# A change to a kernel

A Trainium2 kernel in raw Bass. Each change is traced through the code before it is run; then its result is given, and at the end why.

## The inputs

From the reference program:

~~~python
D_MODEL = 1024
BATCH = 1
SEQ = 512
DEPTH = 1
D_MIX = D_MODEL
D_REC = D_MIX // 2
D_ATT = D_MIX - D_REC
N_LRU_BLOCKS = 8
LRU_BLOCK = D_REC // N_LRU_BLOCKS
LRU_C = 8.0
CONV_WIDTH = 4
HEAD_DIM = 64
N_HEADS = D_ATT // HEAD_DIM
DILATED_PATTERNS = ((128, 1), (512, 4), (2048, 16))
ROPE_THETA = 10000.0
NORM_EPS = 1e-6
NEG_INF = -1e30
D_IN_PROJ = 2 * D_REC + 4 * D_ATT
SPLIT_IDX = (D_REC, 2 * D_REC, 2 * D_REC + D_ATT, 2 * D_REC + 2 * D_ATT, 2 * D_REC + 3 * D_ATT)
DEPTH_2 = 2
GRID_W = 64
CTX_LEN = 256
Q_BLOCK = 128
EPS = 1e-6
N_MOD = 6
A_HEADS = D_MODEL // 256
A_VDIM = 2 * HEAD_DIM
B_HEADS = D_MODEL // 128
B_KV_HEADS = B_HEADS // 4
B_GROUP = B_HEADS // B_KV_HEADS
A_Q = A_HEADS * 2 * HEAD_DIM
A_K = A_HEADS * 2 * HEAD_DIM
A_V = A_HEADS * A_VDIM
B_Q = B_HEADS * HEAD_DIM
B_K = B_KV_HEADS * HEAD_DIM
B_V = B_KV_HEADS * HEAD_DIM
EVEN_SPLITS = [A_Q, A_Q + A_K, A_Q + A_K + A_V, A_Q + A_K + A_V + B_Q, A_Q + A_K + A_V + B_Q + B_K]
MLA_NOPE = 64
def setup_inputs(seed=0):
    out = dict(first_inputs(seed))
    for name, value in second_inputs(seed + 1).items():
        if name != "x":
            out[name + "_2"] = value
    return out
def setup_inputs(seed=0):
    import zlib
    import numpy as np
    out = dict(_drawn_inputs(seed))
    spreads = {}
    factors = {'conv_b': 4.05,
     'b_rg_a': 8.0,
     'b_rg_x': 8.0,
     'b_ada_2': 4.578,
     'norm_mix_2': 3.808,
     'a_qk_norm_2': 6.244,
     'diff_lambda_2': 4.528,
     'a_subln_2': 2.972,
     'b_qk_norm_2': 8.0,
     'mla_q_norm_2': 8.0,
     'mla_kv_norm_2': 5.1,
     'mla_qk_norm_2': 8.0}
    for name, (base, spread) in spreads.items():
        noise = np.random.default_rng([zlib.crc32(name.encode()), seed]).standard_normal(out[name].shape)
        drawn = base * np.exp(spread * noise) if base else spread * noise
        out[name] = __import__('jax').numpy.asarray(drawn.astype(out[name].dtype))
    for name, factor in factors.items():
        out[name] = (out[name] * factor).astype(out[name].dtype)
    return out
~~~

## The kernel

This version passes the check below. Parts that the changes do not touch are left out, as marked.

~~~python
from contextlib import ExitStack
import numpy as np
import concourse.bass as bass
from concourse import mybir
ALU = mybir.AluOpType
ACT = mybir.ActivationFunctionType
F32 = mybir.dt.float32
FR = mybir.dt.float32r
I32 = mybir.dt.int32
U32 = mybir.dt.uint32
AX = mybir.AxisListType.X
D = 1024
# ... lines 13 to 35 left out
def constants():
    ident = np.eye(128, dtype=np.float32)
# ... lines 38 to 47 left out
    def grid(dim):
# ... lines 49 to 51 left out
        row, col = (t // 64).astype(np.float32), (t % 64).astype(np.float32)
# ... lines 53 to 59 left out
class Counts:
    def __init__(self, nc, ctx, known):
        self.nc, self.ctx, self.known = nc, ctx, known
        self.sems, self.n, self.found, self.bank = {}, {}, {}, {}
# ... lines 64 to 67 left out
    def up(self, name, *key, by=1):
        n = self.n[name] = self.n.get(name, 0) + by
        self.found[(name, *key)] = n
        return self.sem(name), by
# ... lines 72 to 77 left out
class Engine:
    def __init__(self, name, engine, counts):
        self.name, self.e, self.c, self.seen = name, engine, counts, {}
    def up(self, name, *key, by=1):
        return self.c.up(name, *key, by=by)
    def read(self, *label):
        return self.c.sem(f"read{self.c.bank[label][0]}"), 1
    def bank_of(self, label):
        return self.c.bank[label][0]
    def wait_ge(self, name, *key):
        if name == "read":
            b, v = self.c.bank[key]
            name = f"read{b}"
        elif name == "full":
            name = f"full{self.c.bank[key][0]}"
            v = self.c.value(name, key)
        else:
            v = self.c.value(name, key)
        if self.seen.get(name, 0) < v:
            self.e.wait_ge(self.c.sem(name), v)
            self.seen[name] = v
class Banks:
    def __init__(self, engine, counts):
        self.e, self.c, self.n = engine, counts, {}
    def fill(self, b, *label):
        n = self.n.get(b, 0)
        if n and self.e.seen.get(f"read{b}", 0) < n:
            self.e.e.wait_ge(self.c.sem(f"read{b}"), n)
            self.e.seen[f"read{b}"] = n
        self.n[b] = n + 1
        self.c.bank[label] = (b, n + 1)
        return b
    def full(self, *label):
        return self.e.up(f"full{self.c.bank[label][0]}", *label)
def program(nc, T, out, known):
    ctx = ExitStack()
    with ctx:
        C = Counts(nc, ctx, known)
        v, s, g, pe, sp = nc.vector, nc.scalar, nc.gpsimd, nc.tensor, nc.sync
        V, S, G, P, Q = (Engine("V", v, C), Engine("S", s, C), Engine("G", g, C), Engine("P", pe, C),
                         Engine("Q", sp, C))
        K = Banks(P, C)
        arena = nc.sbuf_tensor("AR", [128, 207 * 256], F32)
        AR = arena.__enter__()
        arena.__exit__(None, None, None)
        RWX = [ctx.enter_context(nc.sbuf_tensor("RW3", [128, 4096], FR))]
        ctx.enter_context(nc.sbuf_tensor("gap0", [128, 71 * 256], F32))
        RX = ctx.enter_context(nc.sbuf_tensor("RX", [128, 3200], FR))
        RA = ctx.enter_context(nc.sbuf_tensor("RA", [128, 1664], FR))
        ctx.enter_context(nc.sbuf_tensor("gap1", [128, 40 * 256 - 4864], F32))
        RW = [ctx.enter_context(nc.sbuf_tensor(f"RW{i}", [128, 4096], FR)) for i in range(3)] + RWX
        PS = ctx.enter_context(nc.psum_tensor("PS", [128, 8, 512], F32))
        psf = PS[:].rearrange("p b n -> p (b n)")
        def bank(b):
            return PS[:, b, :]
        class Region:
            def __init__(self, kb, size):
                self.at, self.end = int(kb * 256), int((kb + size) * 256)
# ... lines 136 to 143 left out
        GB = [AR[:, (24 + 4 * i) * 256:(28 + 4 * i) * 256] for i in range(4)]
        MS = Region(40, 4)
        RB0, RB1 = (AR[:, (44 + 4 * i) * 256:(48 + 4 * i) * 256] for i in range(2))
        M = Region(52, 11)
        XN0, H0, F0 = 63 * 256, 87 * 256, 111 * 256
        SLOT = [AR[:, (175 + 16 * i) * 256:(191 + 16 * i) * 256] for i in range(2)]
        SLOT += [AR[:, (111 + 16 * i) * 256:(127 + 16 * i) * 256] for i in range(4)] + [AR[:, 16 * 256:32 * 256]]
        XN6 = AR[:, XN0:XN0 + 24 * 256].rearrange("p (j d) -> p j d", j=6)
# ... lines 152 to 163 left out
        ident, sel, mask, inv = M.take(128), M.take(384), M.take(512), M.take(32)
# ... lines 165 to 174 left out
        MC = {j: M.take(16).rearrange("p (k m) -> p k m", m=2) for j in (0, 1, 3, 4)}
        MG = {1: M.take(16).rearrange("p (k m) -> p k m", m=2), 4: M.take(16).rearrange("p (k m) -> p k m", m=2)}
# ... lines 177 to 245 left out
        def slot_freed(e, slot, key):
# ... lines 247 to 255 left out
            elif kind == "oute":
                e.wait_ge("full", "oute", key[1], 5)
            elif kind == "outo":
                e.wait_ge("full", "outo", key[1], 3)
# ... lines 260 to 266 stand in the diff
                e.wait_ge("used1", key)
        RS, SSQ = {}, {}
        def rstd_mem(tag, n, tmp=None):
            tmp = st(3 * n) if tmp is None else tmp
# ... lines 271 to 303 left out
                e.wait_ge("full", "adab", l, j, ada_groups(l, j)[-1][0], 1)
# ... lines 305 to 317 left out
        def pe_ada_mm(l, j, h, b, k0=0, k1=8):
# ... lines 319 to 400 left out
        NORM = {"n1": (X, XN6, 4, 0, -1, (0, 1)), "nc": (CX, XN6[:, 4:6, :], 2, 4, 0, (0, 1)),
# ... lines 402 to 438 left out
        def pe_hT(tag, behind=None):
# ... lines 440 to 458 left out
        def dve_hT(tag):
            sh, sc = MC[NORM[tag][5][0]], MG[NORM[tag][5][1]]
# ... lines 461 to 470 left out
        def act_hT(tag):
            sh, sc = MC[NORM[tag][5][0]], MG[NORM[tag][5][1]]
            mod_wait(S, tag)
            n = 0
            for c in range(8):
                for pi, (j0, nj, m_) in enumerate(HTP[tag]):
                    n += 1
                    if n % 2 == 0:
                        S.wait_ge("full", "hT", tag, c, pi)
                        s.activation(hT_of(tag)[:, c, 128 * j0:128 * (j0 + nj)],
                                     bank(S.bank_of(("hT", tag, c, pi)))[:, 0:128 * nj], ACT.Identity,
                                     bias=sh[:, c, m_:m_ + 1], scale=sc[:, c, m_:m_ + 1])\
# ... lines 483 to 490 stand in the diff
                rest, self.fill = list(fill), []
                for i in range(n):
# ... lines 493 to 498 stand in the diff
                        uses = qp_use[r_]
                        u["cell"] = QP[r_][len(uses) % 2]
                        u["cell_before"] = uses[-2] if len(uses) >= 2 else None
                        uses.append((tag, i))
        def pool_attn(A):
            for i, u in enumerate(A.units):
                r_ = u["row"]
                if u["cell_before"]:
                    G.wait_ge("full", "sc", *u["cell_before"])
# ... lines 508 to 543 stand in the diff
                    nn = u["nk"] // 128
                    b = K.fill(6 + (i // 2 if A.mixed else i) % 2, "pv", A.tag, i)
                    P.wait_ge("read", "tr", A.tag, i)
                    u["vready"](P)
                    ptc = A.Pt[i % len(A.Pt)]
                    for k in range(nn):
                        m = pe.matmul(bank(b)[:, 0:128], ptc[:, 128 * k:128 * k + 128], u["v"](k), start=(k == 0),
                                      stop=(k == nn - 1))
                    m.then_inc(*K.full("pv", A.tag, i))
                i = step - 4
# ... lines 554 to 556 left out
        def act_exp(A, i):
            u = A.units[i]
            nk, p0 = u["nk"], 2 * (i % 2)
            pc = A.Pb[i % len(A.Pb)]
            if i >= 4:
                if A.units[i - 4].get("skip"):
                    S.wait_ge("mix2", A.tag, i - 3)
# ... lines 564 to 570 stand in the diff
            ex.then_inc(*(S.up("exp", A.tag, i) if A.masked else S.read("sc", A.tag, i)))
        def act_attn(A, fill=None):
            n = len(A.units)
            for step in range(n + 4):
                i = step - 1
                if A.mixed and 0 <= i < n and A.units[i].get("mix"):
                    pc = A.Pb[i % len(A.Pb)]
                    S.wait_ge("mixr", A.tag, i)
                    S.wait_ge("read", "sc", A.tag, i)
                    s.activation(pc[:, 0:A.units[i]["nk"]], pc[:, 0:A.units[i]["nk"]], ACT.Copy,
                                 scale=A.rd[:, i % 8:i % 8 + 1]).then_inc(*S.up("mixs", A.tag, i))
                if step < n:
                    act_exp(A, step)
                i = step - 2
                if 0 <= i < n and i % 2 == 0 and not A.units[i].get("skip"):
                    nk = A.units[i]["nk"]
                    if i >= len(A.Pt):
                        S.wait_ge("full", "pv", A.tag, i - len(A.Pt))
                    S.wait_ge("full", "tr", A.tag, i)
                    s.copy(A.Pt[i % len(A.Pt)][:, 0:nk], psf[:, 2048:2048 + nk]).then_inc(*S.read("tr", A.tag, i))
                i = step - 4
                if 0 <= i < n:
                    for it in A.fill[i]:
                        fill(it)
        def dve_max(A, i):
            u = A.units[i]
            nk, p0 = u["nk"], 2 * (i % 2)
            nm = A.mx[:, i % 8:i % 8 + 1]
            sc_ = psf[:, 512 * p0:512 * p0 + nk]
            V.wait_ge("full", "sc", A.tag, i)
            if i >= 8:
                V.wait_ge("exp", A.tag, i - 8) if A.masked else V.wait_ge("read", "sc", A.tag, i - 8)
            if A.masked:
                if i >= 4:
                    V.wait_ge("full", "tr", A.tag, i - 4)
                v.tensor_tensor_reduce(out=A.Pb[i % len(A.Pb)][:, 0:nk], in0=sc_, in1=mask[:, u["moff"]:u["moff"] + nk],
                                       scale=1.0, scalar=-3e38, op0=ALU.add, op1=ALU.max, accum_out=nm)\
                    .then_inc(*V.read("sc", A.tag, i))
                V.wait_ge("read", "sc", A.tag, i)
                v.tensor_scalar(nm, nm, -1.0, None, ALU.mult).then_inc(*V.up("mx", A.tag, i))
            else:
                v.tensor_reduce(nm, sc_, AX, ALU.max, negate=True).then_inc(*V.up("mx", A.tag, i))
        def dve_mid(A, i):
            rd = A.rd[:, i % 8:i % 8 + 1]
# ... lines 615 to 620 left out
        def dve_attn(A, fill=None):
            n = len(A.units)
            for step in range(n + 4):
# ... lines 624 to 629 left out
                if odd:
                    nk = A.units[i]["nk"]
                    pc, p_ = A.Pb[i % len(A.Pb)], A.Pb[(i - 1) % len(A.Pb)]
# ... lines 633 to 638 left out
                if 0 <= i < n and i % 2 and not A.units[i].get("skip"):
                    nk = A.units[i]["nk"]
                    k = i - (len(A.Pt) if not A.mixed else 2 * len(A.Pt))
                    if not A.mixed and i >= len(A.Pt):
                        V.wait_ge("full", "pv", A.tag, i - len(A.Pt))
                    if A.mixed and i >= 2:
                        V.wait_ge("full", "pv", A.tag, i - 2)
                    V.wait_ge("full", "tr", A.tag, i)
                    v.tensor_copy(A.Pt[i % len(A.Pt)][:, 0:nk], psf[:, 2048:2048 + nk])\
                        .then_inc(*V.read("tr", A.tag, i))
                i = step - 3
                if 0 <= i < n and not A.units[i].get("skip"):
                    u = A.units[i]
                    b, vo, dv = V.bank_of(("pv", A.tag, i)), u.get("vo", 0), u["dv"]
                    V.wait_ge("full", "pv", A.tag, i)
                    if A.mixed:
                        v.tensor_copy(u["out"], bank(b)[:, vo:vo + dv]).then_inc(*V.read("pv", A.tag, i))
                    else:
                        V.wait_ge("rd", A.tag, i)
                        v.tensor_scalar(u["out"], bank(b)[:, vo:vo + dv], A.rd[:, i % 8:i % 8 + 1], None, ALU.mult)\
                            .then_inc(*V.read("pv", A.tag, i))
                i = step - 4
# ... lines 661 to 680 stand in the diff
                for j in range(nts):
                    b = K.fill(n % 4, key, h, j)
                    n += 1
                    for c in range(8):
                        m = pe.matmul(bank(b), OT[:, c, 128 * j:128 * j + 128], w[:, c, :], start=(c == 0),
# ... lines 686 to 692 stand in the diff
                    dst = OT[:, c, 128 * j0:128 * (j0 + nj)]
                    if scale_blk is not None and c < 4:
                        s.activation(dst, src, ACT.Copy, scale=scale_blk).then_inc(*S.read("ot", key, k))
                    else:
# ... lines 697 to 703 stand in the diff
                    dst = OT[:, c, 128 * j0:128 * (j0 + nj)]
                    if scale_blk is not None and c < 4:
                        v.tensor_scalar(dst, src, scale_blk, None, ALU.mult).then_inc(*V.read("ot", key, k))
                    else:
                        v.tensor_copy(dst, src).then_inc(*V.read("ot", key, k))
# ... lines 709 to 711 left out
            for h in range(2):
                for j in range(nts):
                    gi = GB[1] if j < 4 else GB[2]
# ... lines 715 to 720 left out
        def pool_outproj(key, tmps):
            n = 0
            for h in range(2):
                for j in range(OUTP[key]):
                    dst = XALL[:, j, 512 * h:512 * h + 512]
                    G.wait_ge("read", key, h, j)
# ... lines 727 to 1075 left out
        units = []
# ... lines 1077 to 1085 left out
        fills = [("lru", i) for i in range(5)] + fine(-1, 2) + [("silu_gb", j) for j in range(4)]
# ... lines 1087 to 1220 left out
                v.scalar_tensor_tensor(mixb[:, j, :], mixb[:, j, :], RS["mix"][1][:, j:j + 1], GB[0], ALU.mult,
                                       ALU.mult).then_inc(*V.up("x1", j, 0))
# ... lines 1223 to 1225 left out
        QK = AR[:, F0:F0 + 14 * 768].rearrange("p (b t) -> p b t", b=14)
        VV = AR[:, F0 + 10752:F0 + 14592].rearrange("p (j n) -> p j n", j=6)
# ... lines 1228 to 1255 left out
        def dve_swap_mul(dst, src, tab, nh, q_, name, *key):
            dv = dst.rearrange("p (h r e f) -> p h r e f", h=nh, r=2, e=2)
# ... lines 1258 to 1268 left out
        behind = [(1, 4), (1, 5)]
# ... lines 1270 to 1338 left out
        def dve_even():
            for kind, *ij in EVEN:
                if kind == "hT":
                    dve_hT("ne")
                elif kind == "hn":
# ... lines 1344 to 1347 left out
                    r_ = RS[("h", i, j)][1]
# ... lines 1349 to 1369 left out
                    else:
                        t = v.tensor_tensor(heads(U_), heads(A_),
                                            gq4[:, tset, :].unsqueeze(1).broadcast_to([128, nh, 64]), ALU.mult)
# ... lines 1373 to 1378 left out
        def QK_ready(e):
            e.wait_ge("read", "hturn", *HTS[-1])
            e.wait_ge("read", "hturn", *HTS[-2])
        def VV_ready(e):
            e.wait_ge("vvb", 5)
# ... lines 1384 to 1389 stand in the diff
            for h in range(4):
                for c in range(2):
                    units.append(dict(q=QK[64 * c:64 * c + 64, h, 128 * j:128 * j + 128], k=QK[:, 4 + h, k0:k0 + nk],
                                      row=c, nk=nk, dv=128, ready=QK_ready, vready=VV_ready,
                                      v=lambda k, h=h, k0=k0: VV[:, k0 // 128 + k, 128 * h:128 * h + 128],
                                      out=O6[:, j, 128 * h:128 * h + 128], skip=(c == 0), mix=(c == 1)))
        ATA = Attn("ea", units, Pb4, PTb)
        units = []
        for j in range(6):
            k0, nk = (0, 768) if j < 4 else (512, 256)
            for h in range(8):
# ... lines 1401 to 1410 stand in the diff
        sq = AR[:, H0 + 4608:H0 + 5120]
        def pe_fillB(it):
            pass
        def act_fillB(it):
            if it[0] == "sq":
                j = it[1]
                S.wait_ge("read", "pv", "ea", 45)
                S.wait_ge("read", "pv", "ea", 47)
                if j:
                    S.wait_ge("sub", j - 1)
                s.activation(sq, O6[:, j, 0:512], ACT.Square).then_inc(*S.up("subsq", j))
            if it[0] == "rstd":
                act_rstd("sub")
        def dve_fillB(it):
# ... lines 1425 to 1433 left out
            if it[0] == "mul":
                j = it[1]
                o3 = O6[:, j, 0:512].rearrange("p (h f) -> p h f", f=128)
                V.wait_ge("rs", "sub")
                v.tensor_tensor(o3, o3, RS["sub"][1][:, 4 * j:4 * j + 4].unsqueeze(2).broadcast_to([128, 4, 128]),
# ... lines 1439 to 1449 stand in the diff
        MLAST = {0: "oute", 1: "outo"}
        XDRAM = {0: T["x_rows"], 1: out.rearrange("a t d -> (a t) d")}
# ... lines 1452 to 1455 left out
        PIECE_AT = {l: {p: i for i, p in enumerate(PIECES[l])} for l in range(2)}
        lt, tk = AR[0:16, H0 + 768:H0 + 1536], AR[0:48, H0:H0 + 512]
        vals, idxu = AR[0:48, H0 + 512:H0 + 576], AR[0:48, H0 + 576:H0 + 640].bitcast(U32)
        idxf = AR[0:48, H0 + 640:H0 + 704]
        def dims(l):
            return (6, 96, 96) if l == 0 else (4, 64, 128)
        def moe_mem(l):
            R = dims(l)[1]
# ... lines 1464 to 1475 left out
        def raw_half(key, hf):
            w = weight(key)
            nk = w.shape[1] // 2
# ... lines 1479 to 1494 left out
        def pe_topk(l):
            nts = dims(l)[0]
# ... lines 1497 to 1523 left out
        def dve_topk(l):
            nts = dims(l)[0]
# ... lines 1526 to 1566 left out
        def act_aff(l):
            nts = dims(l)[0]
# ... lines 1569 to 1618 left out
        def pe_experts(l):
            nts, R, Mc = dims(l)
            xs, yo, ac, xF, aF, XT = moe_mem(l)
            nb_ = 0
            def use(key, outs, op):
                for hf in range(2):
                    i = PIECE_AT[l][(key, hf)]
                    k0 = 4 * key[3] + 2 * hf
# ... lines 1627 to 1719 left out
        def dve_experts(l):
            nts, R, Mc = dims(l)
# ... lines 1722 to 1774 left out
        def pe_experts1():
            xs = moe_mem(1)[0]
            nb_ = 0
            for kind, e, h in moe_order():
# ... lines 1779 to 1792 left out
                else:
# ... lines 1794 to 1802 left out
                    for c in range(4):
                        op = aF1[e % 2][:, c, 64 * h:64 * h + 64] if kind == "down" else xF1[e % 2][:, 4 * h + c, :]
                        for q_ in range(2):
                            m = pe.matmul(bank(b)[64 * q_:64 * q_ + 64, :], op, w[:, c, 512 * q_:512 * q_ + 512],
                                          start=(h == 0 and c == 0), stop=(h == 1 and c == 3),
                                          tile_position=(0, 64 * q_))
# ... lines 1809 to 1857 left out
        def pool_experts(l):
            nts, R, Mc = dims(l)
            xs, yo, ac, xF, aF, XT = moe_mem(l)
            def gather(e):
# ... lines 1862 to 1865 left out
                g.indirect_dma_start(xs[e % 3], None, T["h_rows"],
                                     bass.IndirectOffsetOnAxis(ap=IDX[0:R, e:e + 1], axis=0))\
                    .then_inc(*G.up(f"gath{e % 3}", l, e, by=16))
            def scatter(e):
                if l == 0:
                    G.wait_ge("read", "down", l, e, 0)
                    G.wait_ge("read", "down", l, e, 1)
                else:
                    G.wait_ge("read", "down1", e)
                G.wait_ge("xw", l)
                if e:
                    G.wait_ge("scat", l, e - 1)
                g.indirect_dma_start(XDRAM[l], bass.IndirectOffsetOnAxis(ap=IDX[0:R, e:e + 1], axis=0), yo[e % 2], None,
                                     compute_op=ALU.add).then_inc(*G.up("scat", l, e, by=16))
            G.wait_ge("read", MLAST[l], 1, OUTP[MLAST[l]] - 1)
# ... lines 1881 to 1886 left out
        def act_moe(l):
            tag = f"m{l}"
            if l:
                S.wait_ge("full", "route", 0, 0)
# ... lines 1891 to 1897 stand in the diff
            s.preload_act_table_set("exp_and_others")
            act_experts1() if l else act_experts(l)
        def dve_moe(l):
            tag = f"m{l}"
            res_wait(V, MLAST[l])
# ... lines 1903 to 1922 left out
        def sp_moe(l):
            nts = dims(l)[0]
# ... lines 1925 to 2004 left out
        def dve_odd():
# ... lines 2006 to 2035 left out
            for i, (j0, nj) in enumerate(((0, 4), (4, 2))):
                V.wait_ge("full", "ck", i)
                v.tensor_scalar(ckT[:, 128 * j0:128 * (j0 + nj)], bank(6 + i)[:, 0:128 * nj], col("mla_kv_norm_2"), None,
                                ALU.mult).then_inc(*V.read("ck", i))
        STM = [(AR[:, o_:o_ + 512], AR[:, p_:p_ + 384], AR[:, p_ + 384:p_ + 512], AR[:, p_ + 512:p_ + 544])
               for o_, p_ in ((XN0 + 4096, XN0 + 4608), (H0 + 4608, H0 + 5120), (F0 + 15808, XN0 + 5152))]
        UP = [(j, False) for j in range(6)] + [(j, True) for j in range(4)]
        def up_free(e, gi, k):
            n = 10 * gi + k - 3
            if n >= 0:
                e.wait_ge("full", "ut", n // 10, n % 10)
            else:
                e.wait_ge("full", "ck", 1)
# ... lines 2049 to 2055 stand in the diff
                b = K.fill(6, "ut", gi, k)
                P.wait_ge("upU", gi, k)
                if not UP[k][1]:
                    P.wait_ge("upk", gi, k)
                U_ = STM[(10 * gi + k) % 3][1]
                for h in range(4):
                    m = pe.transpose(bank(b)[0:96, 128 * h:128 * h + 128], U_[:, 96 * h:96 * h + 96], ident)
                m.then_inc(*K.full("ut", gi, k))
            if i < 10:
                j, isq = UP[i]
                b = K.fill(7, "up", gi, i)
                if isq:
                    weight_wait(P, ("qup",))
                    w = weight(("qup",))
                    for c in range(2):
                        P.wait_ge("read", "cq", c)
                    for c in range(2):
                        m = pe.matmul(bank(b)[:, 0:384], cqT[:, c, 128 * j:128 * j + 128],
                                      w[:, c, 384 * gi:384 * gi + 384], start=(c == 0), stop=(c == 1))
                else:
                    weight_wait(P, ("kvup",))
                    w = weight(("kvup",))
                    for c in range(2):
                        P.wait_ge("read", "ck", c)
                    m = pe.matmul(bank(b), ckT[:, 128 * j:128 * j + 128], w[:, 0, 512 * gi:512 * gi + 512], start=True,
                                  stop=True)
                m.then_inc(*K.full("up", gi, i))
        def act_up(gi, i):
            if 0 <= i - 3 < 10:
                k = i - 3
                j, isq = UP[k]
                grp_free(S, gi)
                S.wait_ge("full", "ut", gi, k)
                s.copy(GRP[gi % 2][0 if isq else 1][:, :, 128 * j:128 * j + 128],
                       bank(6)[0:96, :].rearrange("p (h t) -> p h t", h=4)).then_inc(*S.read("ut", gi, k))
            if i < 10:
                j, isq = UP[i]
                A_, U_, W_, q_ = STM[(10 * gi + i) % 3]
                up_free(S, gi, i)
                S.wait_ge("full", "up", gi, i)
                if isq:
                    s.copy(A_[:, 0:384], bank(7)[:, 0:384]).then_inc(*S.up("upA", gi, i))
                    s.activation(U_, bank(7)[:, 0:384], ACT.Square).then_inc(*S.read("up", gi, i))
                else:
                    s.copy(A_, bank(7)).then_inc(*S.up("upA", gi, i))
                    s.activation(U_[:, 0:256].rearrange("p (h f) -> p h f", h=4),
                                 bank(7).rearrange("p (h f) -> p h f", h=4)[:, :, 0:64], ACT.Square)\
                        .then_inc(*S.read("up", gi, i))
            if 0 <= i - 1 < 10:
                k = i - 1
                n_ = 8 if UP[k][1] else 4
                q_ = STM[(10 * gi + k) % 3][3]
                S.wait_ge("upa", gi, k)
                s.activation(q_[:, 8 + n_:8 + 2 * n_], q_[:, 8:8 + n_], ACT.Ln).then_inc(*S.up("upy"))
                S.wait_ge("upy")
                s.activation(q_[:, 8 + n_:8 + 2 * n_], q_[:, 8 + n_:8 + 2 * n_], ACT.Exp, scale=-0.5)\
                    .then_inc(*S.up("upy", gi, k))
        def dve_up(gi, i):
# ... lines 2114 to 2168 left out
        def pool_up(gi, i):
            k = i - 1
            if 0 <= k < 10 and not UP[k][1]:
                j = UP[k][0]
                A_, U_, W_, q_ = STM[(10 * gi + k) % 3]
                grp_free(G, gi)
                G.wait_ge("read", "up", gi, k)
                g.tensor_copy(GRP[gi % 2][2][:, j, :].rearrange("p (h f) -> p h f", h=4),
                              A_.rearrange("p (h f) -> p h f", h=4)[:, :, 64:128]).then_inc(*G.up("upv", gi, j))
                G.wait_ge("kr", 5)
# ... lines 2179 to 2201 stand in the diff
            pe_bcols()
            pe_ada(-1, 0, 7)
            pe_ada(-1, 1, 6)
# ... lines 2205 to 2209 left out
            pe_attn(AT1, pe_fill1)
            pe_ybT()
            pe_wout()
# ... lines 2213 to 2219 stand in the diff
            pe_ada(1, 2, 7)
            pe_hT("no")
# ... lines 2222 to 2232 stand in the diff
            dve_bcols()
            dve_ada(-1, 0)
            dve_ada(-1, 1)
# ... lines 2236 to 2245 left out
            dve_attn(AT1, dve_fill1)
# ... lines 2247 to 2252 left out
            dve_tables()
            dve_even()
            V.wait_ge("full", "even", 4, 5)
# ... lines 2256 to 2262 stand in the diff
            dve_moe(0)
            dve_ada(1, 1)
            V.wait_ge("xr", 0)
            dve_norm("no")
            dve_ada(1, 2)
            dve_hT("no")
            dve_tables_odd()
# ... lines 2270 to 2279 stand in the diff
            act_loads()
            s.preload_act_table_set("natural_log_exp_and_others")
            act_silu()
# ... lines 2283 to 2292 left out
            act_attn(AT1, act_fill1)
# ... lines 2294 to 2297 left out
            act_rstd("mix")
            s.preload_act_table_set("natural_log_exp_and_others")
            act_grid()
            S.wait_ge("x1", 3)
            act_norm("ne")
            act_even()
# ... lines 2304 to 2310 stand in the diff
            s.preload_act_table_set("natural_log_exp_and_others")
            S.wait_ge("xr", 0)
            act_norm("no")
            act_hT("no")
            act_gmt()
# ... lines 2316 to 2325 stand in the diff
            g.memset(WAX, 0.0).then_inc(*G.up("wax0", 0))
            g.memset(sl, 0.0).then_inc(*G.up("slz"))
            g.memset(sl2, 0.0).then_inc(*G.up("slz", 0))
# ... lines 2329 to 2340 stand in the diff
            for i, (key, src) in enumerate(LOADS):
                slot, no, (k, n) = LOAD_AT[key]
                if i == 1:
                    sp_loads()
                    Q.wait_ge("d0", "x")
# ... lines 2346 to 2351 left out
                if key == ("ada", 1, 2, 1):
                    Q.wait_ge("scat", 0, 15)
                    sp.dma_start(XALL, T["x_rows"].rearrange("(j p) d -> p j d", p=128))\
                        .then_inc(*Q.up("xr", 0, by=16))
                if slot == 2 and key[0:2] in (("ada", 0), ("ada", 1)) or key[0:2] in (("gate", 0), ("up", 0)):
                    Q.wait_ge("full", "oute", 1, 5)
# ... lines 2358 to 2364 stand in the diff
                sp.dma_start(dst if len(src.shape) == 2 else dst.rearrange("p (c n) -> p c n", c=k), src).then_inc(*Q.up(f"w{slot}", key, by=16))
            Q.wait_ge("scat", 1, 15)
        tensor()
# ... lines 2368 to 2398 left out
~~~

## The check

Each version is built for the chip and then run in the instruction-level simulator with its race detector on. The run must end, and the outputs must be finite and agree with the reference within bounds. A version can fail by a data race, a semaphore race, a deadlock, NaN or inf, wrong values, a read of memory that it has not written, or a refusal by the build. The simulator fills memory that was never written with NaN and refuses most reads of bytes that still belong to an earlier tile. The race detector takes semaphore waits and drains, with what follows from them, as order. Queue order serves between TensorE's matmuls and transposes, except in the row-tile case below; on another engine it does not order a compute instruction's write after an earlier compute instruction's read, whatever the distance. It also counts as data races, when nothing orders them, two engines on one PSUM bank and 32-partition quadrant, reads included; two matmuls from different row tiles of one tiling mode into one bank and quadrant; and two Pool instructions in which different Q7 cores both read or both write the same 16 partitions, the cores being counted from each operand's start partition. A wait on an engine's compute instruction covers its earlier compute instructions. Most reads of SBUF or PSUM bytes last written under another tensor's name are refused, padding included.

## Change 1, to the kernel above

~~~diff
--- before.py
+++ after.py
@@ -260,7 +260,7 @@
             elif kind == "odd":
                 e.wait_ge("full", "odd", 5)
             elif kind in ("qup", "kvup"):
-                e.wait_ge("full", "pv", "o3", 15)
+                e.wait_ge("full", "up", 3, 9)
             elif key[1] == 0:
                 e.wait_ge("split", key, 1)
             else:
@@ -483,8 +483,9 @@
                             .then_inc(*S.read("hT", tag, c, pi))
         qp_use = [[], []]
         class Attn:
-            def __init__(self, tag, units, Pb, Pt, masked=False, fill=()):
+            def __init__(self, tag, units, Pb, Pt, masked=False, fill=(), fills=None, Rb=None):
                 self.tag, self.units, self.Pb, self.Pt, self.masked = tag, units, Pb, Pt, masked
+                self.Rb = Rb
                 self.mx, self.den, self.rd = st(16), st(8), st(8)
                 self.mixed = bool(units[-1].get("mix"))
                 n = len(units)
@@ -493,6 +494,8 @@
                     k = -(-len(rest) // (n - i))
                     self.fill.append(rest[:k])
                     rest = rest[k:]
+                if fills is not None:
+                    self.fill = [fills.get(i, []) for i in range(n)]
                 for i, u in enumerate(units):
                     r_ = u.get("row")
                     if r_ is not None:
@@ -508,36 +511,43 @@
                 u["ready"](G)
                 G.wait_ge("qz", 0)
                 g.tensor_copy(u["cell"][64 * r_:64 * r_ + 64, :], u["q"]).then_inc(*G.up("qp", A.tag, i))
+        def pe_scores(A, i):
+            u = A.units[i]
+            p0, nk = 2 * (i % 2), u["nk"]
+            K.fill(p0, "sc", A.tag, i)
+            if nk > 512:
+                K.fill(p0 + 1, "sc2", A.tag, i)
+                K.n[p0 + 1] -= 1
+            u["ready"](P)
+            if u.get("row") is not None:
+                P.wait_ge("qp", A.tag, i)
+            q = u["cell"] if u.get("row") is not None else u["q"]
+            for a in range(0, nk, 512):
+                e_ = min(nk, a + 512)
+                m = pe.matmul(PS[:, p0 + a // 512, 0:e_ - a], q, u["k"][:, a:e_], start=True, stop=True)
+            m.then_inc(*K.full("sc", A.tag, i))
+        def pe_turn_p(A, i, behind=None):
+            pc = A.Pb[i % len(A.Pb)]
+            K.fill(4, "tr", A.tag, i)
+            if A.units[i].get("mix"):
+                P.wait_ge("mix2", A.tag, i)
+            else:
+                P.wait_ge("exp", A.tag, i) if A.masked else P.wait_ge("read", "sc", A.tag, i)
+            for k in range(A.units[i]["nk"] // 128):
+                m = pe.transpose(PS[:, 4 + k // 4, 128 * (k % 4):128 * (k % 4) + 128],
+                                 pc[:, 128 * k:128 * k + 128], ident)
+            if behind is not None:
+                k = A.units[i]["nk"] // 128
+                m = pe.transpose(PS[:, 4 + k // 4, 128 * (k % 4):128 * (k % 4) + 128], behind, ident)
+            m.then_inc(*K.full("tr", A.tag, i))
         def pe_attn(A, fill=None):
             n = len(A.units)
             for step in range(n + 4):
                 if step < n:
-                    i, u = step, A.units[step]
-                    p0, nk = 2 * (i % 2), u["nk"]
-                    K.fill(p0, "sc", A.tag, i)
-                    if nk > 512:
-                        K.fill(p0 + 1, "sc2", A.tag, i)
-                        K.n[p0 + 1] -= 1
-                    u["ready"](P)
-                    if u.get("row") is not None:
-                        P.wait_ge("qp", A.tag, i)
-                    q = u["cell"] if u.get("row") is not None else u["q"]
-                    for a in range(0, nk, 512):
-                        e_ = min(nk, a + 512)
-                        m = pe.matmul(PS[:, p0 + a // 512, 0:e_ - a], q, u["k"][:, a:e_], start=True, stop=True)
-                    m.then_inc(*K.full("sc", A.tag, i))
+                    pe_scores(A, step)
                 i = step - 2
                 if 0 <= i < n and not A.units[i].get("skip"):
-                    pc = A.Pb[i % len(A.Pb)]
-                    K.fill(4, "tr", A.tag, i)
-                    if A.units[i].get("mix"):
-                        P.wait_ge("mix2", A.tag, i)
-                    else:
-                        P.wait_ge("exp", A.tag, i) if A.masked else P.wait_ge("read", "sc", A.tag, i)
-                    for k in range(A.units[i]["nk"] // 128):
-                        m = pe.transpose(PS[:, 4 + k // 4, 128 * (k % 4):128 * (k % 4) + 128],
-                                         pc[:, 128 * k:128 * k + 128], ident)
-                    m.then_inc(*K.full("tr", A.tag, i))
+                    pe_turn_p(A, i)
                 i = step - 3
                 if 0 <= i < n and not A.units[i].get("skip"):
                     u = A.units[i]
@@ -564,7 +574,7 @@
                 else:
                     S.wait_ge("full", "tr", A.tag, i - 4)
             if i >= 8:
-                S.wait_ge("rd", A.tag, i - 8)
+                S.wait_ge("rd", A.tag, i - 8 + (i % 2 == 0 and A.Rb is not None))
             S.wait_ge("mx", A.tag, i)
             ex = s.activation(pc[:, 0:nk], pc[:, 0:nk] if A.masked else psf[:, 512 * p0:512 * p0 + nk], ACT.Exp,
                               bias=A.mx[:, i % 8:i % 8 + 1], accum_out=A.den[:, i % 8:i % 8 + 1])
@@ -661,20 +671,127 @@
                 if 0 <= i < n:
                     for it in A.fill[i]:
                         fill(it)
+        def pool_pairs(A, fill=None):
+            n = len(A.units)
+            for step in range(n + 4):
+                if step < n and A.units[step].get("row") is not None:
+                    u = A.units[step]
+                    r_ = u["row"]
+                    if u["cell_before"]:
+                        G.wait_ge("full", "sc", *u["cell_before"])
+                    u["ready"](G)
+                    G.wait_ge("qz", 0)
+                    if step >= 4 and step % 2 == 0:
+                        G.wait_ge("rb", A.tag, step - 3)
+                    g.tensor_copy(u["cell"][64 * r_:64 * r_ + 64, :], u["q"]).then_inc(*G.up("qp", A.tag, step))
+                i = step - 2
+                if i % 2 and 0 <= i < n:
+                    if A.units[i].get("row") is not None:
+                        G.wait_ge("qp", A.tag, min(step, n - 1))
+                    G.wait_ge("rd", A.tag, i)
+                    if i >= 4:
+                        G.wait_ge("full", "tr", A.tag, i - 4)
+                    g.tensor_copy(A.Rb[i // 2 % 2].rearrange("p (r f) -> p r f", r=2),
+                                  A.rd[:, (i - 1) % 8:(i - 1) % 8 + 2].unsqueeze(2).broadcast_to([128, 2, 64]))\
+                        .then_inc(*G.up("rb", A.tag, i))
+                i = step - 4
+                if 0 <= i < n:
+                    for it in A.fill[i]:
+                        fill(it)
+        def pe_pairs(A, fill=None):
+            n = len(A.units)
+            for step in range(n + 4):
+                if step < n:
+                    pe_scores(A, step)
+                i = step - 4
+                if 0 <= i < n:
+                    for it in A.fill[i]:
+                        fill(it)
+                i = step - 2
+                if 0 <= i < n:
+                    if i % 2:
+                        P.wait_ge("rb", A.tag, i)
+                    pe_turn_p(A, i, A.Rb[i // 2 % 2] if i % 2 else None)
+                i = step - 3
+                if i % 2 and 0 <= i < n:
+                    nn = A.units[i]["nk"] // 128
+                    b = K.fill(6, "pv", A.tag, i)
+                    P.wait_ge("read", "tr", A.tag, i)
+                    A.units[i]["vready"](P)
+                    for k in range(nn):
+                        for r_ in range(2):
+                            u = A.units[i - 1 + r_]
+                            ptc = A.Pt[(i - 1 + r_) % len(A.Pt)]
+                            m = pe.matmul(bank(b)[64 * r_:64 * r_ + 64, 0:128], u["v"](k),
+                                          ptc[:, 128 * k:128 * k + 128], start=(k == 0), stop=(k == nn - 1),
+                                          tile_position=(0, 64 * r_))
+                    m.then_inc(*K.full("pv", A.tag, i))
+        def pt_free(e, A, i):
+            k = i - len(A.Pt)
+            if k >= 0:
+                e.wait_ge("read" if k % 2 else "full", "pv", A.tag, k + 1 - k % 2)
+        def act_pairs(A, fill=None):
+            n = len(A.units)
+            for step in range(n + 4):
+                i = step - 2
+                if i % 2 and 0 <= i < n:
+                    nk = A.units[i]["nk"] + 128
+                    pt_free(S, A, i)
+                    S.wait_ge("full", "tr", A.tag, i)
+                    s.copy(A.Pt[i % len(A.Pt)][:, 0:nk], psf[:, 2048:2048 + nk]).then_inc(*S.read("tr", A.tag, i))
+                if step < n:
+                    act_exp(A, step)
+                i = step - 4
+                if 0 <= i < n:
+                    for it in A.fill[i]:
+                        fill(it)
+        def dve_pairs(A, fill=None):
+            n = len(A.units)
+            for step in range(n + 4):
+                i = step - 4
+                if i % 2 and 0 <= i < n:
+                    b = V.bank_of(("pv", A.tag, i))
+                    nk = A.units[i]["nk"]
+                    V.wait_ge("read", "tr", A.tag, i)
+                    V.wait_ge("full", "pv", A.tag, i)
+                    v.tensor_tensor(A.units[i]["out"], bank(b)[:, 0:128], A.Pt[i % len(A.Pt)][:, nk:nk + 128], ALU.mult)\
+                        .then_inc(*V.read("pv", A.tag, i))
+                if step < n:
+                    dve_max(A, step)
+                i = step - 1
+                if i % 2 and 0 <= i < n:
+                    a = (i - 1) % 8
+                    V.wait_ge("read", "sc", A.tag, i - 1)
+                    V.wait_ge("read", "sc", A.tag, i)
+                    if i >= 8:
+                        V.wait_ge("rb", A.tag, i - 8)
+                    v.reciprocal(A.rd[:, a:a + 2], A.den[:, a:a + 2]).then_inc(*V.up("rd", A.tag, i))
+                i = step - 2
+                if i % 2 == 0 and 0 <= i < n:
+                    nk = A.units[i]["nk"]
+                    pt_free(V, A, i)
+                    V.wait_ge("full", "tr", A.tag, i)
+                    v.tensor_copy(A.Pt[i % len(A.Pt)][:, 0:nk], psf[:, 2048:2048 + nk])\
+                        .then_inc(*V.read("tr", A.tag, i))
+                i = step - 4
+                if 0 <= i < n:
+                    for it in A.fill[i]:
+                        fill(it)
         OUTP = {"oute": 6, "outo": 4}
-        def ot_parts(nts):
-            return [(c, j0, nj) for c in range(8) for (j0, nj) in ([(0, 4), (4, 2)] if nts == 6 else [(0, 4)])]
+        def ot_parts(key):
+            return [(c, j0, nj) for c in range(4) for (j0, nj) in ((0, 4), (4, 2))] if key == "oute" else []
         def pe_outproj(key, O, OT):
             nts = OUTP[key]
-            for k, (c, j0, nj) in enumerate(ot_parts(nts)):
+            for k, (c, j0, nj) in enumerate(ot_parts(key)):
                 b = K.fill(4 + k % 2, "ot", key, k)
                 for j in range(nj):
                     m = pe.transpose(bank(b)[:, 128 * j:128 * j + 128], O[:, j0 + j, 128 * c:128 * c + 128], ident)
                 m.then_inc(*K.full("ot", key, k))
             n = 0
-            k = len(ot_parts(nts))
-            P.wait_ge("read", "ot", key, k - 1)
-            P.wait_ge("read", "ot", key, k - 2)
+            k = len(ot_parts(key))
+            if k:
+                P.wait_ge("read", "ot", key, k - 1)
+                P.wait_ge("read", "ot", key, k - 2)
             for h in range(2):
                 weight_wait(P, (key, h))
                 w = weight((key, h))
@@ -686,7 +803,7 @@
                                       stop=(c == 7))
                     m.then_inc(*K.full(key, h, j))
         def act_outproj(key, OT, scale_blk):
-            for k, (c, j0, nj) in enumerate(ot_parts(OUTP[key])):
+            for k, (c, j0, nj) in enumerate(ot_parts(key)):
                 if k % 2 == 0:
                     S.wait_ge("full", "ot", key, k)
                     src = bank(S.bank_of(("ot", key, k)))[:, 0:128 * nj]
@@ -697,7 +814,7 @@
                         s.copy(dst, src).then_inc(*S.read("ot", key, k))
         def dve_outproj(key, OT, scale_blk, tmps, l):
             nts = OUTP[key]
-            for k, (c, j0, nj) in enumerate(ot_parts(nts)):
+            for k, (c, j0, nj) in enumerate(ot_parts(key)):
                 if k % 2:
                     V.wait_ge("full", "ot", key, k)
                     src = bank(V.bank_of(("ot", key, k)))[:, 0:128 * nj]
@@ -1384,6 +1501,8 @@
         O6 = XN6
         Pb4 = [AR[:, H0 + 768 * i:H0 + 768 * i + 768] for i in range(4)]
         PTb = [AR[:, H0 + 3072 + 768 * i:H0 + 3840 + 768 * i] for i in range(2)]
+        RbA = [AR[:, H0 + 4096 + 128 * i:H0 + 4224 + 128 * i] for i in range(2)]
+        OT = AR[:, F0:F0 + 6144].rearrange("p (c t) -> p c t", c=8)
         units = []
         for j in range(6):
             k0, nk = (0, 768) if j < 4 else (512, 256)
@@ -1401,10 +1520,10 @@
                 r = h % 2
                 kb_ = 12 if h // 4 == r else 13
                 units.append(dict(q=QK[64 * r:64 * r + 64, 8 + h // 2, 128 * j:128 * j + 128],
-                                  k=QK[:, kb_, k0:k0 + nk], row=r, vo=64 * (h // 4), nk=nk, dv=64, ready=QK_ready,
-                                  vready=VV_ready, v=lambda k, k0=k0: VV[:, k0 // 128 + k, 512:640],
-                                  out=O6[:, j, 512 + 64 * h:576 + 64 * h]))
-        ATB = Attn("eb", units, Pb4, PTb,
+                                  k=QK[:, kb_, k0:k0 + nk], row=r, nk=nk, ready=QK_ready, vready=VV_ready,
+                                  v=lambda k, h=h, k0=k0: VV[:, k0 // 128 + k, 512 + 64 * (h // 4):576 + 64 * (h // 4)],
+                                  out=OT[:, 4 + h // 2, 128 * j:128 * j + 128]))
+        ATB = Attn("eb", units, Pb4, [AR[:, H0 + 3072:H0 + 4096], GB[0], GB[3]], Rb=RbA,
                    fill=[("sq", j) for j in range(6)] + [("rstd",)] + [("mul", j) for j in range(6)])
         ssA, gsc = st(24), st(1)
         rstd_mem("sub", 24)
@@ -1439,11 +1558,9 @@
                                 ALU.mult).then_inc(*V.up("subo", j))
         def dve_gsc():
             v.tensor_scalar(gsc, col("a_subln_2"), 1.0 - LAM0, None, ALU.mult).then_inc(*V.up("gsc", 0))
-        OT = AR[:, F0:F0 + 6144].rearrange("p (c t) -> p c t", c=8)
         tmps = [AR[:, H0 + 512 * i:H0 + 512 * i + 512] for i in range(2)]
         def pe_oute():
             P.wait_ge("subo", 5)
-            P.wait_ge("read", "pv", "eb", 46)
             P.wait_ge("read", "pv", "eb", 47)
             pe_outproj("oute", O6, OT)
         norm_mem("m0")
@@ -1891,7 +2008,6 @@
                 S.wait_ge("full", "route", 0, 1)
             s.dma_start(wrt.rearrange("p (h c) e -> p h (c e)", h=2), T["w_router_2"][l].rearrange("(h p c) e -> p h (c e)", h=2, c=4)).then_inc(*S.up("rt", l, by=16))
             res_wait(S, MLAST[l])
-            S.wait_ge("full", "ot", MLAST[l], len(ot_parts(OUTP[MLAST[l]])) - 1)
             act_norm(tag)
             act_hT(tag)
             act_aff(l)
@@ -2049,7 +2165,7 @@
                 e.wait_ge("full", "odd", 5)
         def grp_free(e, gi):
             if gi >= 2:
-                e.wait_ge("full", "pv", f"o{gi - 2}", 15)
+                e.wait_ge("full", "pv", "o", 16 * (gi - 2) + 15)
         def pe_up(gi, i):
             if 0 <= i - 3 < 10:
                 k = i - 3
@@ -2179,23 +2295,24 @@
                 G.wait_ge("upr", gi, k)
                 g.tensor_copy(U_.rearrange("p (h f) -> p h f", h=4)[:, :, 64:96],
                               krn[:, j, :].unsqueeze(1).broadcast_to([128, 4, 32])).then_inc(*G.up("upk", gi, k))
-        O4 = XN6
-        OT4 = AR[:, F0:F0 + 4096].rearrange("p (c t) -> p c t", c=8)
-        ATO = []
+        OT4 = AR[:, XN0:XN0 + 4096].rearrange("p (c t) -> p c t", c=8)
+        units, fills = [], {}
         for gi in range(4):
             def ready(e, gi=gi):
                 e.wait_ge("read", "ut", gi, 9)
             def vready(e, gi=gi):
                 e.wait_ge("upv", gi, 5)
             qTg, kTg, Vg = GRP[gi % 2]
-            units = []
-            for hh in range(4):
+            for hp in range(2):
                 for j in range(4):
-                    units.append(dict(q=qTg[:, hh, 128 * j:128 * j + 128], k=kTg[:, hh, :], nk=768, dv=64,
-                                      vo=64 * (hh % 2), ready=ready, vready=vready,
-                                      v=lambda k, hh=hh, Vg=Vg: Vg[:, k, 128 * (hh // 2):128 * (hh // 2) + 128],
-                                      out=O4[:, j, 256 * gi + 64 * hh:256 * gi + 64 * hh + 64]))
-            ATO.append(Attn(f"o{gi}", units, Pb4, PTb, fill=[("up", gi + 1, i) for i in range(13)] if gi < 3 else []))
+                    for hh in (2 * hp, 2 * hp + 1):
+                        units.append(dict(q=qTg[:, hh, 128 * j:128 * j + 128], k=kTg[:, hh, :], nk=768, ready=ready,
+                                          vready=vready, v=lambda k, hh=hh, Vg=Vg: Vg[:, k, 64 * hh:64 * hh + 64],
+                                          out=OT4[:, 2 * gi + hp, 128 * j:128 * j + 128]))
+            if gi < 3:
+                for i in range(13):
+                    fills.setdefault(max(0, 16 * gi - 2 + i), []).append(("up", gi + 1, i))
+        ATO = Attn("o", units, Pb4, [GB[0], GB[2], GB[3]], fills=fills, Rb=RbA)
         norm_mem("m1")
         def tensor():
             pe_cols()
@@ -2213,7 +2330,7 @@
             pe_hT("nc")
             pe_even()
             pe_attn(ATA)
-            pe_attn(ATB, pe_fillB)
+            pe_pairs(ATB, pe_fillB)
             pe_oute()
             pe_moe(0)
             pe_ada(1, 1, 6)
@@ -2222,11 +2339,9 @@
             pe_odd()
             for i in range(13):
                 pe_up(0, i)
-            for gi in range(4):
-                pe_attn(ATO[gi], lambda it: pe_up(it[1], it[2]))
-            P.wait_ge("read", "pv", "o3", 14)
-            P.wait_ge("read", "pv", "o3", 15)
-            pe_outproj("outo", O4, OT4)
+            pe_pairs(ATO, lambda it: pe_up(it[1], it[2]))
+            P.wait_ge("read", "pv", "o", 63)
+            pe_outproj("outo", None, OT4)
             pe_moe(1)
         def vector():
             dve_silu()
@@ -2256,7 +2371,7 @@
             V.wait_ge("full", "hturn", *HTS[-1])
             dve_attn(ATA)
             V.wait_ge("full", "pv", "ea", 47)
-            dve_attn(ATB, dve_fillB)
+            dve_pairs(ATB, dve_fillB)
             dve_gsc()
             V.wait_ge("gsc", 0)
             dve_outproj("oute", OT, gsc, tmps, 0)
@@ -2270,10 +2385,7 @@
             dve_odd()
             for i in range(13):
                 dve_up(0, i)
-            for gi in range(4):
-                if gi:
-                    V.wait_ge("full", "pv", f"o{gi - 1}", 15)
-                dve_attn(ATO[gi], lambda it: dve_up(it[1], it[2]))
+            dve_pairs(ATO, lambda it: dve_up(it[1], it[2]))
             dve_outproj("outo", OT4, None, tmps, 1)
             dve_moe(1)
         def scalar():
@@ -2304,7 +2416,7 @@
             S.wait_ge("full", "even", 4, 5)
             act_attn(ATA)
             S.wait_ge("full", "pv", "ea", 47)
-            act_attn(ATB, act_fillB)
+            act_pairs(ATB, act_fillB)
             S.wait_ge("gsc", 0)
             act_outproj("oute", OT, gsc)
             act_moe(0)
@@ -2316,10 +2428,7 @@
             act_odd()
             for i in range(13):
                 act_up(0, i)
-            for gi in range(4):
-                if gi:
-                    S.wait_ge("full", "pv", f"o{gi - 1}", 15)
-                act_attn(ATO[gi], lambda it: act_up(it[1], it[2]))
+            act_pairs(ATO, lambda it: act_up(it[1], it[2]))
             act_outproj("outo", OT4, None)
             act_moe(1)
         def gpsimd():
@@ -2329,12 +2438,12 @@
             g.memset(RB0, 0.0).then_inc(*G.up("rb0", 0))
             pool_attn(AT1)
             pool_attn(ATA)
-            pool_attn(ATB)
+            pool_pairs(ATB, lambda it: None)
             pool_outproj("oute", tmps)
             pool_experts(0)
-            for gi in range(4):
-                for i in range(13):
-                    pool_up(gi, i)
+            for i in range(13):
+                pool_up(0, i)
+            pool_pairs(ATO, lambda it: pool_up(it[1], it[2]))
             pool_outproj("outo", tmps)
             pool_experts(1)
         def sync():
@@ -2358,7 +2467,7 @@
                 if slot == 6:
                     Q.wait_ge("xw", 0)
                 if slot >= 2 and key[0:3] == ("ada", 1, 5) or key[0:2] in (("gate", 1), ("up", 1)):
-                    Q.wait_ge("full", "outo", 1, 3)
+                    Q.wait_ge("full", "pv", "o", 63)
                 if no:
                     slot_freed(Q, slot, users[slot][no - 1])
                 dst = SLOT[slot][:, 0:k * n]
~~~

### Trace

1. The hunks in order.
- `slot_freed` for qup/kvup waits `full up 3 9`.
- `Attn` gains `fills` and `Rb`.
- `pe_scores` and `pe_turn_p` are split out, the latter with an extra `behind` transpose.
- The rd wait in `act_exp` is shifted for even i when `Rb` is set.
- New `pool_pairs`, `pe_pairs`, `act_pairs`, `dve_pairs` and `pt_free`: semaphore `rb`, pv always in bank 6, tr in banks 4/5.
- `ot_parts` covers only c 0..3 of oute.
- `RbA` is H0+4096..4352. OT is defined earlier. ATB writes OT chunks 4..7, with Pt at H0+3072, GB[0], GB[3].
- The S wait on `full ot` goes from `act_moe`.
- `grp_free` uses the tag "o".
- OT4 moves from F0 to XN0. ATO is one 64-unit Attn with Pt in GB[0], GB[2], GB[3].
- The driver calls change, and the l=1 weight-load guard becomes `full pv o 63`.

2. Layout of the product. For ATB, i = 8j+h, so pair (i-1, i) is heads (even, odd). The matmul takes `u["v"](k)` [128 keys, 64] stationary and `ptc` [128 keys, 128 queries] moving. The output is [64, 128] at partitions 64*r_, with `tile_position=(0, 64 * r_)`. That is O transposed, and chunk 4+h//2 with rows 64*(h%2)+f equals old column 512+64h+f. V columns 512+64*(h//4) match the old `vo`. For ATO, chunk 2gi+hp with rows 64*(hh%2) equals old column 256gi+64hh. The values line up.

3. Do the two interleaved accumulation groups in one bank destroy each other's bits? The PSUM page puts the cleared region at bank × written quadrants. Rows 0-63 and 64-127 are different quadrants. Both tiles have row position 0, so they are column tiles, not row tiles. Each group's `start` leaves the other intact.

4. Scaling. `Rb` is rd[q, r] repeated 64 times; its transpose is rd[r, q] on row 64r+f. For nk=768, k=6: bank 5, columns 256..383. For nk=256, k=2: bank 4, columns 256..383. S copies `nk + 128` = 896 or 384 words into 1024-word buffers, and V reads `nk:nk + 128`. The multiply has one PSUM input and one SBUF input, which is legal.

5. Pt reuse with three buffers. For i=3 (S), k=0: wait `full pv 1`, whose matmuls read Pt[0]. For i=4 (V), k=1: wait `read pv 1`, V's own multiply at step 5; the copy of 4 is at step 6. For i=47, k=44: `full pv 45`. The buffer is always free and the wait comes from an earlier step.

6. Statistics. `rd` exists only for odd i. exp 8 waits rd 1, exp 9 waits rd 1, exp 10 waits rd 3, so both den slots have been read. The reciprocal waits `rb i-8` before overwriting rd, and both `read sc` counts before reading den. Rb itself is rewritten after `full tr i-4`. These orders are complete.

7. Pool cores. An odd qp writes partitions 64..127 with cores 0-3, while the Rb copy writes them with cores 4-7. Step 3 waits qp 3 before rb 1, and step 4 waits `rb` 1 before the next qp. At the end, `min(step, n - 1)` gives qp 47. Both directions are guarded.

8. Deadlock in ATB, at steps 2 to 5. At step 3 PE issues scores 3, then waits rb 1. Pool step 3 needs rd 1 from V step 2, which needs exp 0 and 1. S step 3 waits tr 1 before exp 3, and tr 1 does not depend on exp 3. V step 3 needs only sc 3. At step 4 PE does pv 1, and V multiplies it at step 5. A middle trip has the same offsets. At step 49 rb 47 comes out, pv 47 follows at 50, and the multiply at 51 is the last of n+4 steps.

9. Deadlock in ATO, where PE fills now precede the turn. Unit 0 carries up(1,0), up(1,1), up(1,2), all at step 4. PE's third needs `read up 1 1`, which S gives before it waits `upa` (1,0). PE then issues tr 2, V copies it, V reaches its fills, and `upa` arrives. From i=3 on, PE needs `upU` for k=i-3. `dve_up` is left out, so the fill in which V makes it is not visible. Pool asks for `upr` at k=i-1, which suggests V is ahead by then. No printed line closes a cycle.

10. Group recycling. up(2,i) runs at steps 18+i, and `grp_free` needs pv 15, issued at PE step 18. up(2,12) is at step 30, before scores 32. up(3,i) runs at steps 34..46, needs pv 31 from step 34, and ends before scores 48. up(1,12) sits at unit 10, step 14, before 16.

11. ATB addresses. OT chunks 4..7 are F0+3072..6143, which are QK blocks 4..7, the A keys. V waits `full pv ea 47` first, and the A scores precede that on PE. B uses blocks 8..13. RbA and Pt[0] overlap the old PTb, whose last reader is that same pv; Pool reaches RbA only through rd 1. sq starts at H0+4608, above RbA's end at 4352.

12. ATO addresses. OT4 is XN0..XN0+4095, the same bytes the old O4 took (j 0..3), and STM begins at XN0+4096. Can the m1 norm overwrite OT4 while outo still reads it? `res_wait(S, MLAST[l])` takes no j, and its body is left out. Residual completion goes through Pool's `read outo` wait and so through `full outo`. On that reading the removed ot wait is also covered.

13. GB buffers. outo uses GB[1] for j<4, which no Pt takes. oute uses GB[1] and GB[2], and ATB takes GB[0] and GB[3]. GB[0]'s reader, x1, is long done. Slot 6 spans 16..32 KiB, so it covers GB[0] and GB[1]. Its loads wait `xw` 0, after ATB; which keys use it later is left out.

14. Early weight loads. Slots 2..5 (111..175 KiB) hold F data in layer 1. After pv o 63, PE has read the last Q, K and V, and OT4 no longer sits there. The qup/kvup slots are last read at up 3 9.

15. Shared counts. read4 is raised by both V and S, and read6 by V (pv) and S (ut). `K.fill` withholds each fill until the prior read, so no wait can be met by the wrong increment. PE waits `read pv eb 47` / `o 63`; V's earlier multiplies are covered by it. `outo` has no ot parts, and `if k:` avoids index -1.

16. Weighing. No printed line yields a fault. What remains are the omitted `dve_up` order against PE's earlier fills (a hang) and the GB contents. The riskiest new access is V's write of OT4 in XN0 followed by outo's reads, closed by `P.wait_ge("read", "pv", "o", 63)`. The forecast is a pass.

Verdict before the run: it passes the check (chance of passing: 77 in 100).

### Result

The version passed the check. It also gave the right result on a Trainium2 chip.

## Why change 1 passed

A near version deadlocked:

~~~text
DeadlockException: Deadlock detected!
simulate(): machine quiescent with 34 timeline(s) still parked — deadlock:
  core 0 I-12549: parked on SemWait { wait: SyncWait { sync_type: semaphore, id: 119, ant_name: Some("s_full2"), wait_mode: sem_ge_imm, wait_value: Some(89), wait_reg: None }, receive_overhead_ns: 7 }
  core 0 I-16143: parked on SemWait { wait: SyncWait { sync_type: semaphore, id: 101, ant_name: Some("s_full7"), wait_mode: sem_ge_imm, wait_value: Some(123), wait_reg: None }, receive_overhead_ns: 8 }
[cut]
~~~

From that version to this one (the hunks that bear on the fault; 2 others are left out):

~~~diff
--- before.py
+++ after.py
@@ -704,4 +704,8 @@
                 if step < n:
                     pe_scores(A, step)
+                i = step - 4
+                if 0 <= i < n:
+                    for it in A.fill[i]:
+                        fill(it)
                 i = step - 2
                 if 0 <= i < n:
@@ -712,5 +716,5 @@
                 if i % 2 and 0 <= i < n:
                     nn = A.units[i]["nk"] // 128
-                    b = K.fill(6 + i // 2 % 2, "pv", A.tag, i)
+                    b = K.fill(6, "pv", A.tag, i)
                     P.wait_ge("read", "tr", A.tag, i)
                     A.units[i]["vready"](P)
@@ -723,8 +727,4 @@
                                           tile_position=(0, 64 * r_))
                     m.then_inc(*K.full("pv", A.tag, i))
-                i = step - 4
-                if 0 <= i < n:
-                    for it in A.fill[i]:
-                        fill(it)
         def pt_free(e, A, i):
             k = i - len(A.Pt)
@@ -749,4 +749,12 @@
             n = len(A.units)
             for step in range(n + 4):
+                i = step - 4
+                if i % 2 and 0 <= i < n:
+                    b = V.bank_of(("pv", A.tag, i))
+                    nk = A.units[i]["nk"]
+                    V.wait_ge("read", "tr", A.tag, i)
+                    V.wait_ge("full", "pv", A.tag, i)
+                    v.tensor_tensor(A.units[i]["out"], bank(b)[:, 0:128], A.Pt[i % len(A.Pt)][:, nk:nk + 128], ALU.mult)\
+                        .then_inc(*V.read("pv", A.tag, i))
                 if step < n:
                     dve_max(A, step)
@@ -767,11 +775,4 @@
                         .then_inc(*V.read("tr", A.tag, i))
                 i = step - 4
-                if i % 2 and 0 <= i < n:
-                    b = V.bank_of(("pv", A.tag, i))
-                    nk = A.units[i]["nk"]
-                    V.wait_ge("read", "tr", A.tag, i)
-                    V.wait_ge("full", "pv", A.tag, i)
-                    v.tensor_tensor(A.units[i]["out"], bank(b)[:, 0:128], A.Pt[i % len(A.Pt)][:, nk:nk + 128], ALU.mult)\
-                        .then_inc(*V.read("pv", A.tag, i))
                 if 0 <= i < n:
                     for it in A.fill[i]:
@@ -2312,5 +2312,5 @@
             if gi < 3:
                 for i in range(13):
-                    fills.setdefault(16 * gi + i * 11 // 13, []).append(("up", gi + 1, i))
+                    fills.setdefault(max(0, 16 * gi - 2 + i), []).append(("up", gi + 1, i))
         ATO = Attn("o", units, Pb4, [GB[0], GB[2], GB[3]], fills=fills, Rb=RbA)
         norm_mem("m1")
~~~

The easiest place to break was the PSUM banks that pv shares with the projection fills. `pe_up` fills bank 6 for `ut` and bank 7 for `up`, and `K.fill` makes PE wait for the previous tenant's read.

In the near version pv alternated banks 6 and 7, PE ran its fills after pv, and V multiplied after `dve_max`. By its schedule, at step 6 PE puts pv 3 in bank 7, then up(1,3) must fill bank 7 and waits for V's multiply of 3. V reaches that at step 7 only after `dve_max` of unit 7, which waits for bank 2 scores that PE issues after the blocked fill. Likely the printed waits are these: `s_full2` >= 89 is V's wait for scores, and `s_full7` >= 123 a wait for the projection.

Here `b = K.fill(6, "pv", A.tag, i)` leaves bank 7 to the projections. The PE fills stand before the turn and pv, so at an odd step s the newest pv is s-4, and at an even step it is s-5. V multiplies the pair s-4 at the top of step s, before `dve_max`, and the pair s-5 one step earlier. A `ut` fill of bank 6 is therefore freed without any later score. The rule is in the code: `K.fill` waits, and each queue issues in order.

The trace in hindsight. The outcome was right, but the real risk was closed only in part. Step 8 traced the rb, tr and pv order, and step 9 traced the first three fills in bank 7. Neither followed a `ut` fill of bank 6 behind pv; step 15 treated read6 only as a shared count, and step 16 ranked the OT4 write as riskiest. The pass in the simulator and the right result on the chip settle step 9's doubt about `dve_up` and step 13's about slot 6 for this program. Steps 9, 12 and 13 rested partly on left-out lines.

To carry over. When fills share PSUM banks with a software-pipelined loop, trace for each `K.fill` whether the previous tenant's read sits, on its own engine, behind a wait for something the filling engine issues later.
